# Two-layer mixer block with top-k attention and gathered product-key experts

A Trainium2 kernel in raw Bass, and a series of changes to it. Each change is traced through the code, then its result is given.

A leg runs the mixer part of one 128-row block (projections, a state recurrence, gated and top-k attention, product-key routing) while the expert rows routed earlier are gathered and summed. Pool fetches U and V rows into two eight-slot rings. VectorE takes a dot product per U row, ScalarE applies tanh and writes scaled identities into `diag`, and TensorE multiplies these by the V rows into `py`. VectorE, ScalarE and TensorE interleave this chain with their mixer work by calling `gathered(n)`, which runs steps up to n - 1 that have not yet run. Counting semaphores such as `act_pre`, `act_th`, `w_ready`, `diag_ready`, `mixed` and `dots` order the chain, and every engine obeys its own program order, so the placement of the calls decides whether each count can arrive.

## The inputs

The reference program's inputs, by name, type and shape:

~~~text
x: float32 [1, 512, 1024]
c: float32 [1, 1024]
norm1_g: float32 [2, 1024]
norm2_g: float32 [2, 1024]
w_mod: float32 [2, 1024, 6144]
b_mod: float32 [2, 6144]
w_in: float32 [2, 1024, 1732]
ssm_a_re_log: float32 [2, 16, 64]
ssm_a_im: float32 [2, 16, 64]
ssm_b_re: float32 [2, 16, 64, 16]
ssm_b_im: float32 [2, 16, 64, 16]
ssm_c_re: float32 [2, 16, 16, 64]
ssm_c_im: float32 [2, 16, 16, 64]
ssm_d: float32 [2, 256]
ssm_log_dt: float32 [2, 16]
ssm_w_glu: float32 [2, 256, 256]
ssm_b_glu: float32 [2, 256]
gmlp_w_sp: float32 [2, 4, 128, 128]
gmlp_b_sp: float32 [2, 4, 128]
kv_norm_g: float32 [2, 128]
w_uk: float32 [2, 8, 64, 128]
w_uv: float32 [2, 8, 128, 64]
w_out: float32 [2, 1024, 1024]
peer_w_q: float32 [2, 1024, 1024]
peer_k1: float32 [2, 128, 64]
peer_k2: float32 [2, 128, 64]
peer_u: float32 [2, 16384, 1024]
peer_v: float32 [2, 16384, 1024]
final_g: float32 [1024]
~~~

## The kernel

This version passes the check below. Parts that the changes do not touch are left out, as marked.

~~~python
import math
from contextlib import ExitStack
import concourse.bass as bass
from concourse import mybir
F32 = mybir.dt.float32
I32 = mybir.dt.int32
U32 = mybir.dt.uint32
ALU = mybir.AluOpType
ACT = mybir.ActivationFunctionType
AXX = mybir.AxisListType.X
D = 1024
T = 128
SEQ = 512
NB = SEQ // T
DEPTH = 2
KT = D // 128
EPS = 1e-6
IN_W = 1732
AH, AHD, RANK = 8, 64, 128
IH = 4
TOPK = 128
PH, PK, NKEY = 8, 16, 128
HK = PH * PK
NEXP = NKEY * NKEY
NR = 8
GB = 2
NBAT = HK // GB
AHEAD = NR // GB
LEAD = 2
ND = 4
NEG = -1e30
GONE = -3e38
GELU_A, GELU_S = 0.044715, math.sqrt(2.0 / math.pi)
C_V, C_Q, C_CKV, C_QI, C_KI, C_WI = 512, 768, 1280, 1408, 1664, 1728
GROUPS = [(0, 512), (512, 512), (1024, 512), (1536, IN_W - 1536)]
SHIFT1, SCALE1, GATE1, SHIFT2, SCALE2, GATE2 = range(6)
PACE = {
    "start": [3], "projected": [8, 10, 12, 14], "states": [16], "gated": [18],
    "picked": [20 + (r + 1) * 3 // 4 for r in range(16)],
    "heads": [32 + (h + 1) * 3 // 2 for h in range(8)],
    "values": [45], "x1": [47], "h2": [50], "queries": [50],
    "routing": [52, 54, 56, 57, 59, 61],
}
def upto(stage, i=0):
    return PACE[stage][i]
NAMES = """x_in ss1 h_ready hT_ps hT_sb proj_ps proj_sb ki_cached bu_ps bu_used prods y_ps glu_in glu_th
yg_ready z_ps z_th vn_ready ckvn_ready g_ps mix_ready ckvT_ps ckv_cached sc_ps relu_sb qa_ps qa_sb
lg_ps lg_used nmax exp_done p_ready pt_ps pt_sb o_ps o_sb yc_ps yc_sb out_ps x1_ready ss2 h2_ready
h2T_ps h2T_sb pq_ps pq_sb s_ps top_ready gexp routed chain act_pre act_th w_ready diag_ready dots
mixed xn_ready x_stored x1_loaded x1_saved cc_exp crep_ready e_ready e_ps mod_ps mod_added params c_loaded w_l0 w_l1
gain_in state_re debug""".split()
def build(nc, A, out, debug=None):
    ctx = ExitStack()
    with ctx:
        def sb(name, cols, dt=F32, rows=128):
            return ctx.enter_context(nc.sbuf_tensor(name, [rows, cols], dt))
        def ps(name, cols):
            return ctx.enter_context(nc.psum_tensor(name, [128, cols], F32))
        ringU = [sb(f"ringU{i}", D) for i in range(NR)]
        ringV = [sb(f"ringV{i}", D) for i in range(NR)]
        wring = [sb(f"wring{i}", KT * 512) for i in range(2)]
# ... lines 62 to 69 left out
        CCre, nCre, nCim = sb("CCre", 256), sb("nCre", 256), sb("nCim", 256)
        wglu, wuk, wuv, wsT = sb("wglu", 512), sb("wuk", 512), sb("wuv", 512), sb("wsT", 512)
        kT, kvg, bsp = sb("kT", 128), sb("kvg", 128), sb("bsp", 512, rows=1)
        ckv_all, ckvT_all, kiT_all = sb("ckv_all", 512), sb("ckvT_all", 512), sb("kiT_all", 512)
        nd0 = sb("nd0", 512)
        ident = sb("ident", 128)
        diag = sb("diag", ND * 128)
        ones = sb("ones", 64, rows=1)
        gate_w, gate_g = sb("gate_w", HK), sb("gate_g", HK)
        idx_w, idx_g = sb("idx_w", HK, U32), sb("idx_g", HK, U32)
        val, vix = sb("val", 256), sb("vix", 256, U32)
        cv, cpos = sb("cv", HK), sb("cpos", HK, U32)
        m8 = sb("m8", 8)
# ... lines 83 to 86 left out
        state = sb("state", 16)
        abat, atmp = sb("abat", 2 * GB), sb("atmp", 2 * GB)
        wbat = sb("wbat", 2 * GB)
        py = ps("py", D)
        pj = [ps("pj0", 512), ps("pj1", 512)]
        pw = ps("pw", 4 * 512)
        x_mid = nc.dram_tensor("x_mid", [SEQ, D], F32, kind="Internal").ap()
        x_mix = nc.dram_tensor("x_mix", [SEQ, D], F32, kind="Internal").ap()
        ux = A["peer_u"].rearrange("l e d -> (l e) d")
        vx = A["peer_v"].rearrange("l e d -> (l e) d")
        def col(i, n=1):
            return cols[:, i:i + n]
        SS1, RS1, SS2, RS2, B128, LIMP, PCOL, HALF, ODD = range(9)
        V5, R5, MU, DEN, NM, RD, WSC, DSK, BGH, CACT, EVEN = 9, 14, 19, 23, 31, 39, 47, 51, 53, 55, 63
        S = {n: ctx.enter_context(nc.semaphore(n)) for n in NAMES}
        nums = sorted(s.num for s in S.values())
        assert nums == list(range(nums[0], nums[0] + len(nums)))
        arrive = ctx.enter_context(nc.semaphore("arrive"))
        go = {e: ctx.enter_context(nc.semaphore("go_" + e)) for e in ("pool", "act", "pe", "dve")}
        landU = [ctx.enter_context(nc.semaphore(f"landU{i}")) for i in range(NR)]
        landV = [ctx.enter_context(nc.semaphore(f"landV{i}")) for i in range(NR)]
        consts = ctx.enter_context(nc.semaphore("consts"))
        LAND = 16 * HK // NR
        NPAR = 35
        def meet(eng, name):
            eng.drain().then_inc(arrive, 1)
            eng.wait_ge(go[name], 1)
            eng.sem_inc(go[name], -1)
# ... lines 115 to 128 left out
        def is_first(b):
            return isinstance(b, int) and b == 0
        @block.gpsimd
        def _(pool):
            pool.memset(ident[:, :], 0.0).then_inc(consts, 1)
            pool.memset(ones[:, :], 1.0).then_inc(consts, 1)
            pool.memset(ckv_all[:, :], 0.0).then_inc(consts, 1)
# ... lines 136 to 140 left out
            pool.wait_ge(consts, 8)
            pool.affine_select(out=ident[:, :], in_=ident[:, :], compare_op=ALU.not_equal, fill=1.0,
                               base=0, pattern=[[-1, 128]], channel_multiplier=1).then_inc(consts, 1)
            def leg(l, b, mixers, g, before):
                def rows(ring, land, src, j, freed, idx):
                    for k in range(j * GB, (j + 1) * GB):
                        if k >= NR and g is not None:
                            pool.wait_ge(freed, k - NR + 1)
                        pool.indirect_dma_start(
                            out=ring[k % NR][:, :], out_offset=None, in_=src,
                            in_offset=bass.IndirectOffsetOnAxis(ap=idx[:, k % HK:k % HK + 1], axis=0),
                        ).then_inc(land[k % NR], 16)
                if g is not None:
                    for j in range(AHEAD, AHEAD + LEAD):
                        rows(ringU, landU, ux, j, S["dots"], idx_g)
                    for j in range(AHEAD, NBAT):
                        if j + LEAD < NBAT:
                            rows(ringU, landU, ux, j + LEAD, S["dots"], idx_g)
                        rows(ringV, landV, vx, j, S["mixed"], idx_g)
                if mixers:
                    pool.wait_ge(S["routed"], 1)
                    for j in range(NBAT, NBAT + AHEAD):
                        rows(ringU, landU, ux, j, S["dots"], idx_w)
                    for j in range(NBAT, NBAT + AHEAD):
                        rows(ringV, landV, vx, j, S["mixed"], idx_w)
                meet(pool, "pool")
            legs(pool, leg)
        @block.scalar
        def _(a):
            def leg(l, b, mixers, g, before):
                done = [0]
                def gathered(n):
                    if g is None:
                        return
                    while done[0] < n:
                        j = done[0]
                        if j < NBAT:
                            a.wait_ge(S["act_pre"], j + 1)
                            a.activation(atmp[:, (j % 2) * GB:(j % 2 + 1) * GB], atmp[:, (j % 2) * GB:(j % 2 + 1) * GB],
                                         ACT.Tanh, scale=GELU_S).then_inc(S["act_th"], 1)
                        if j >= 1:
                            a.wait_ge(S["w_ready"], j)
                            for k in range((j - 1) * GB, j * GB):
                                if k >= ND:
                                    a.wait_ge(S["mixed"], k - ND + 1)
                                a.activation(diag[:, (k % ND) * 128:(k % ND + 1) * 128], ident[:, :], ACT.Copy,
                                             scale=wbat[:, k % (2 * GB):k % (2 * GB) + 1]).then_inc(S["diag_ready"], 1)
                        done[0] += 1
                def copy(dst, src, sem):
                    a.activation(dst, src, ACT.Copy).then_inc(S[sem], 1)
                if mixers:
                    if is_first(b):
                        a.wait_ge(S["c_loaded"], 16)
                        a.activation(cols[:, EVEN - 8:EVEN], sm[:, 312:320], ACT.Exp, scale=-1.0).then_inc(S["cc_exp"], 1)
                    a.wait_ge(S["x_in"], 16)
                    if is_first(b):
                        gathered(5)
                        a.wait_ge(S["mod_added"], 24)
                    a.activation(hh[:, :], xs[:, :], ACT.Square, accum_out=col(SS1)).then_inc(S["ss1"], 1)
                    gathered(upto("start"))
                    for n in range(2):
                        a.wait_ge(S["hT_ps"], n + 1)
                        copy(hT[:, n * 512:(n + 1) * 512], pj[n][:, :], "hT_sb")
                    for n in range(4):
# ... lines 205 to 207 left out
                        if n < 3:
                            gathered(upto("projected", n))
                    copy(kiT_all[:, bass.ds(b * T, T)], pj[1][:, 128:256], "ki_cached")
                    gathered(upto("states"))
                    a.wait_ge(S["ckvT_ps"], 1)
                    copy(ckvT_all[:, bass.ds(b * T, T)], pj[1][:, 256:384], "ckv_cached")
                    copy(ckv_all[:, bass.ds(b * T, T)], wk[:, 1664:1792], "ckv_cached")
                    a.wait_ge(S["glu_in"], 1)
                    a.activation(wk[:, 256:512], wk[:, 256:512], ACT.Tanh, scale=GELU_S).then_inc(S["glu_th"], 1)
                    gathered(upto("gated"))
                    a.wait_ge(S["z_ps"], 1)
                    for j in range(2):
# ... lines 220 to 225 left out
                    for n in range(2):
                        a.wait_ge(S["qa_ps"], n + 1)
                        a.activation(hh[:, n * 512:(n + 1) * 512], pj[n][:, :], ACT.Copy,
                                     scale=AHD ** -0.5).then_inc(S["qa_sb"], 1)
                    gathered(upto("picked", 15))
                    def evac_p(h):
                        a.wait_ge(S["pt_ps"], h + 1)
                        if h >= 2:
                            a.wait_ge(S["o_ps"], h - 1)
                        copy(hT[:, (h % 2) * 512:(h % 2 + 1) * 512], pj[h % 2][:, :], "pt_sb")
                        if h in (3, 7):
                            a.wait_ge(S["o_ps"], h + 1)
                            if h == 3:
                                a.wait_ge(S["mix_ready"], 2)
                            copy(pr[:, (h // 4) * 512:(h // 4 + 1) * 512], pw[:, 1024:1536], "o_sb")
                    for h in range(AH):
# ... lines 242 to 246 left out
                        if h >= 1:
                            evac_p(h - 1)
                        gathered(upto("heads", h))
                    evac_p(AH - 1)
                    a.wait_ge(S["yc_ps"], 1)
                    copy(mixT[:, 512:1024], pw[:, 1536:2048], "yc_sb")
                    gathered(upto("values"))
                    a.wait_ge(S["x1_ready"], 2)
                    gathered(upto("x1"))
                    a.activation(wk[:, 1024:2048], xs[:, :], ACT.Square, accum_out=col(SS2)).then_inc(S["ss2"], 1)
                    gathered(upto("h2"))
                    for n in range(2):
                        a.wait_ge(S["h2T_ps"], n + 1)
                        copy(hT[:, n * 512:(n + 1) * 512], pj[n][:, :], "h2T_sb")
                    for n in range(2):
                        a.wait_ge(S["pq_ps"], n + 1)
                        copy(pr[:, n * 512:(n + 1) * 512], pj[n][:, :], "pq_sb")
                        if n == 0:
                            gathered(upto("queries"))
                    gathered(upto("routing", 4))
                    a.wait_ge(S["top_ready"], 1)
                    a.activation(gate_w[:, :], gate_w[:, :], ACT.Exp).then_inc(S["gexp"], 1)
                gathered(NBAT + 1)
                meet(a, "act")
            legs(a, leg)
        @block.tensor
        def _(t):
            t.wait_ge(consts, 9)
            def leg(l, b, mixers, g, before):
                done = [0]
                def gathered(n):
                    if g is None:
                        return
                    while done[0] < n:
                        j = done[0]
                        if j >= 1:
                            for k in range((j - 1) * GB, j * GB):
                                t.wait_ge(S["diag_ready"], k + 1)
                                t.wait_ge(landV[k % NR], before + 16 * (k // NR + 1))
                                for c in range(2):
                                    mm = t.matmul(py[:, c * 512:(c + 1) * 512], diag[:, (k % ND) * 128:(k % ND + 1) * 128],
                                                  ringV[k % NR][:, c * 512:(c + 1) * 512], start=k == 0, stop=k == HK - 1)
                                mm.then_inc(S["mixed"], 1)
                        done[0] += 1
                def turn(dst, src, last=None):
                    m = t.transpose(dst, src, ident[:, :])
                    if last:
                        m.then_inc(S[last], 1)
                wn = [0]
                def weights():
                    n = wn[0]
                    wn[0] += 1
                    t.wait_ge(S[f"w_l{n % 2}"], 16 * (n // 2 + 1))
                    return wring[n % 2]
                if mixers:
                    if is_first(b):
# ... lines 303 to 312 left out
                        for n in range(12):
                            wt = weights()
                            if n >= 2:
                                t.wait_ge(S["mod_added"], n - 1)
                            for k in range(KT):
                                mm = t.matmul(pj[n % 2][:, :], mixT[:, k * 128:(k + 1) * 128], wt[:, k * 512:(k + 1) * 512],
                                              start=k == 0, stop=k == KT - 1)
                            mm.then_inc(S["mod_ps"], 1)
                            gathered(n // 2)
                    gathered(1)
                    t.wait_ge(S["h_ready"], 1)
                    for k in range(KT):
                        turn(pj[k // 4][:, (k % 4) * 128:(k % 4 + 1) * 128], hh[:, k * 128:(k + 1) * 128],
                             "hT_ps" if k % 4 == 3 else None)
                    t.wait_ge(S["hT_sb"], 2)
                    def across(dst, wt, gc, c0, width, last=None):
                        for k in range(KT):
                            mm = t.matmul(dst, wt[:, k * gc + c0:k * gc + c0 + width], hT[:, k * 128:(k + 1) * 128],
                                          start=k == 0, stop=k == KT - 1)
                        return mm
                    def along(dst, wt, gc, c0, width):
                        for k in range(KT):
                            mm = t.matmul(dst, hT[:, k * 128:(k + 1) * 128], wt[:, k * gc + c0:k * gc + c0 + width],
                                          start=k == 0, stop=k == KT - 1)
                        return mm
                    wt = weights()
                    for f in range(4):
                        mm = across(pj[0][:, f * 128:(f + 1) * 128], wt, 512, f * 128, 128)
                    mm.then_inc(S["proj_ps"], 1)
                    gathered(upto("projected", 0) - 1)
                    wt = weights()
                    along(pj[1][:, 0:256], wt, 512, 0, 256)
                    for f in range(2):
                        mm = across(pj[1][:, 256 + f * 128:384 + f * 128], wt, 512, 256 + f * 128, 128)
                    mm.then_inc(S["proj_ps"], 1)
                    t.wait_ge(S["proj_sb"], 1)
                    for ri, BB in enumerate((BBre, BBim)):
                        for j in range(2):
                            for q in range(4):
                                mm = t.matmul(pw[:, q * 512 + ri * 256 + j * 128:q * 512 + ri * 256 + (j + 1) * 128],
                                              BB[32 * q:32 * q + 32, j * 128:(j + 1) * 128],
                                              pr[32 * q:32 * q + 32, j * 128:(j + 1) * 128], start=True, stop=True)
                    mm.then_inc(S["bu_ps"], 1)
                    gathered(upto("projected", 1) - 1)
                    wt = weights()
                    for f in range(2):
                        across(pj[0][:, f * 128:(f + 1) * 128], wt, 512, f * 128, 128)
                    along(pj[0][:, 256:384], wt, 512, 256, 128)
                    across(pj[0][:, 384:512], wt, 512, 384, 128).then_inc(S["proj_ps"], 1)
                    gathered(upto("projected", 2) - 1)
                    wt = weights()
                    gc = GROUPS[3][1]
                    t.wait_ge(S["proj_sb"], 2)
                    across(pj[1][:, 0:128], wt, gc, 0, 128)
                    across(pj[1][0:64, 128:256], wt, gc, 128, 64)
                    across(pj[1][64:128, 128:256], wt, gc, 128, 64)
                    along(pj[1][:, 256:260], wt, gc, 192, 4).then_inc(S["proj_ps"], 1)
                    gathered(upto("projected", 3) - 1)
                    t.wait_ge(S["prods"], 1)
                    t.wait_ge(S["proj_sb"], 3)
# ... lines 373 to 379 left out
                    mm.then_inc(S["y_ps"], 1)
                    gathered(upto("states") - 1)
                    t.wait_ge(S["vn_ready"], 1)
                    t.wait_ge(S["ki_cached"], 1)
# ... lines 384 to 390 left out
                    turn(pj[1][:, 256:384], wk[:, 1664:1792], "ckvT_ps")
                    gathered(upto("gated") - 1)
                    t.wait_ge(S["yg_ready"], 1)
                    for jo in range(2):
# ... lines 395 to 416 left out
                    def logits(h):
                        if h >= 2:
                            t.wait_ge(S["lg_used"], h - 1)
                        q = hh[:, (h % 2) * 512 + (h // 2) * 128:(h % 2) * 512 + (h // 2 + 1) * 128]
                        t.matmul(pw[:, (h % 2) * 512:(h % 2 + 1) * 512], q, ckvT_all[:, :],
                                 start=True, stop=True).then_inc(S["lg_ps"], 1)
                    def values(h):
                        t.wait_ge(S["p_ready"], h + 1)
                        if h >= 2:
# ... lines 426 to 436 left out
                    for h in range(AH):
                        logits(h)
                        if h >= 1:
                            values(h - 1)
                        gathered(upto("heads", h) - 1)
                    values(AH - 1)
                    t.wait_ge(S["o_sb"], 2)
                    for h in range(AH):
                        mm = t.matmul(pw[64 * (h % 2):64 * (h % 2) + 64, 1536 + (h // 2) * 128:1664 + (h // 2) * 128],
                                      wuv[:, h * 64:(h + 1) * 64], pr[:, h * 128:(h + 1) * 128], start=True, stop=True)
                    mm.then_inc(S["yc_ps"], 1)
                    gathered(upto("values") - 1)
                    t.wait_ge(S["yc_sb"], 1)
                    for n in range(2):
                        wt = weights()
                        for k in range(KT):
                            mm = t.matmul(pj[n][:, :], mixT[:, k * 128:(k + 1) * 128], wt[:, k * 512:(k + 1) * 512],
                                          start=k == 0, stop=k == KT - 1)
                        mm.then_inc(S["out_ps"], 1)
                    gathered(upto("h2") - 1)
                    t.wait_ge(S["h2_ready"], 1)
                    for k in range(KT):
                        turn(pj[k // 4][:, (k % 4) * 128:(k % 4 + 1) * 128], hh[:, k * 128:(k + 1) * 128],
                             "h2T_ps" if k % 4 == 3 else None)
                    t.wait_ge(S["h2T_sb"], 2)
                    for n in range(2):
                        wt = weights()
                        for f in range(4):
                            mm = across(pj[n][:, f * 128:(f + 1) * 128], wt, 512, f * 128, 128)
                        mm.then_inc(S["pq_ps"], 1)
                        if n == 0:
                            gathered(upto("queries") - 1)
                    t.wait_ge(S["pq_sb"], 2)
                    for half in range(2):
                        for f in range(PH):
                            mm = t.matmul(pw[:, (half * 8 + f) * 128:(half * 8 + f + 1) * 128], pr[64 * half:64 * half + 64, f * 128:(f + 1) * 128],
                                          kT[64 * half:64 * half + 64, :], start=True, stop=True)
                    mm.then_inc(S["s_ps"], 1)
                    gathered(upto("routing", 4) - 1)
                gathered(NBAT + 1)
                meet(t, "pe")
            legs(t, leg)
        @block.vector
        def _(v):
# ... lines 481 to 491 left out
            def leg(l, b, mixers, g, before):
                done, chained = [0], [0]
                def link(ins):
                    chained[0] += 1
                    ins.then_inc(S["chain"], 1)
                    v.wait_ge(S["chain"], chained[0])
                def note(ins):
                    chained[0] += 1
                    ins.then_inc(S["chain"], 1)
                def settled():
                    v.wait_ge(S["chain"], chained[0])
                def weigh(j):
                    v.wait_ge(S["act_th"], j + 1)
                    s = slice((j % 2) * GB, (j % 2 + 1) * GB)
                    link(v.scalar_tensor_tensor(wbat[:, s], atmp[:, s], 1.0, abat[:, s], ALU.add, ALU.mult))
                    v.tensor_tensor(wbat[:, s], wbat[:, s], gate_g[:, j * GB:(j + 1) * GB], ALU.mult).then_inc(S["w_ready"], 1)
                def gathered(n):
                    if g is None:
                        return
                    while done[0] < n:
                        j = done[0]
                        if j < NBAT:
                            s = slice((j % 2) * GB, (j % 2 + 1) * GB)
                            for k in range(j * GB, (j + 1) * GB):
                                v.wait_ge(landU[k % NR], before + 16 * (k // NR + 1))
                                c = k % (2 * GB)
                                v.tensor_tensor_reduce(out=ringU[k % NR][:, :], in0=ringU[k % NR][:, :], in1=h2g[:, :],
                                                       scale=1.0, scalar=0.0, op0=ALU.mult, op1=ALU.add,
                                                       accum_out=abat[:, c:c + 1]).then_inc(S["dots"], 1)
                            v.wait_ge(S["dots"], (j + 1) * GB)
                            link(v.tensor_tensor(atmp[:, s], abat[:, s], abat[:, s], ALU.mult))
                            link(v.tensor_scalar(atmp[:, s], atmp[:, s], GELU_A, 1.0, ALU.mult, ALU.add))
                            v.tensor_tensor(atmp[:, s], atmp[:, s], abat[:, s], ALU.mult).then_inc(S["act_pre"], 1)
                        if j >= 1:
                            if j >= 3:
                                v.wait_ge(S["diag_ready"], (j - 2) * GB)
                            weigh(j - 1)
                        done[0] += 1
                def rsqrt(dst, src, bits):
                    tmp = bits.bitcast(F32)
                    link(v.tensor_scalar(bits, src.bitcast(I32), 1, None, ALU.logical_shift_right))
                    link(v.tensor_scalar(dst.bitcast(I32), bits, -1.0, float(0x5f3759df), ALU.mult, ALU.add))
                    for _ in range(3):
                        link(v.tensor_tensor(tmp, dst, dst, ALU.mult))
                        link(v.tensor_tensor(tmp, tmp, src, ALU.mult))
                        link(v.tensor_scalar(tmp, tmp, -0.5, 1.5, ALU.mult, ALU.add))
                        link(v.tensor_tensor(dst, dst, tmp, ALU.mult))
                def sm8(i):
                    return sm[:, i * 8:(i + 1) * 8]
# ... lines 541 to 556 left out
                def parameters():
# ... lines 558 to 641 left out
                    def by8(x):
                        return x.unsqueeze(2).broadcast_to([128, 8, 16])
                    def v3(x):
                        return x.rearrange("p (m h) -> p m h", m=8)
# ... lines 646 to 676 left out
                    link(v.memset(wsT[64:128, :].rearrange("p (h t) -> p h t", h=4)[:, :, 0:64], 0.0))
                    link(v.tensor_scalar(cols[:, BGH:BGH + 2], cols[:, BGH:BGH + 2], 0.5, None, ALU.mult))
                    link(v.memset(state[:, :], 0.0))
                    link(v.memset(col(B128), 0.0))
                    link(v.tensor_scalar(col(LIMP), col(HALF), 64.0, 64.0, ALU.mult, ALU.add))
                    link(v.tensor_tensor(col(LIMP), col(LIMP), col(PCOL), ALU.subtract))
                    gathered(0)
                    for n in range(12):
                        v.wait_ge(S["mod_ps"], n + 1)
                        v.tensor_tensor(modb[:, n * 512:(n + 1) * 512], modb[:, n * 512:(n + 1) * 512], pj[n % 2][:, :],
                                        ALU.add).then_inc(S["mod_added"], 1)
                        gathered(n // 2)
                    v.wait_ge(S["mod_added"], 12)
                    for i, gain in ((SCALE1, hh), (SCALE2, hT)):
                        m = modb[:, i * D:(i + 1) * D]
                        v.scalar_tensor_tensor(m, m, 1.0, gain[:, :], ALU.add, ALU.mult).then_inc(S["mod_added"], 6)
                    v.wait_ge(S["mod_added"], 24)
                def mod(i, c0=0, n=D):
                    return modb[:, i * D + c0:i * D + c0 + n]
                def normed(ss, rs, scale, shift, ready):
                    link(v.tensor_scalar(col(ss), col(ss), 1.0 / D, EPS, ALU.mult, ALU.add))
                    rsqrt(col(rs), col(ss), it[:, 2:3])
                    link(v.scalar_tensor_tensor(hh[:, :], xs[:, :], col(rs), mod(scale), ALU.mult, ALU.mult))
                    v.tensor_tensor(hh[:, :], hh[:, :], mod(shift), ALU.add).then_inc(S[ready], 1)
                def mixer():
                    if is_first(b):
                        parameters()
                    else:
                        link(v.tensor_scalar(col(B128), col(B128), 128.0, None, ALU.add))
                        link(v.tensor_scalar(col(LIMP), col(LIMP), 128.0, None, ALU.add))
                    gathered(2)
                    v.wait_ge(S["ss1"], 1)
                    normed(SS1, RS1, SCALE1, SHIFT1, "h_ready")
                    gathered(upto("projected", 1))
                    v.wait_ge(S["bu_ps"], 1)
                    pq = pw[:, :].rearrange("p (q r x) -> p q r x", q=4, r=2)
                    bre, bim = pq[:, :, 0, :], pq[:, :, 1, :]
                    def q4(x):
                        return x.rearrange("p (q x) -> p q x", q=4)
# ... lines 716 to 724 left out
                    link(v.tensor_tensor(t3, t3, t4, ALU.subtract))
                    gathered(upto("projected", 2))
                    for m in range(8):
                        ms = slice(m * 128, (m + 1) * 128)
# ... lines 729 to 731 left out
                    settled()
                    gathered(upto("projected", 3))
                    note(v.tensor_tensor(t1, t2, cosT[:, :], ALU.mult))
                    note(v.tensor_tensor(t3, t4, sinT[:, :], ALU.mult))
# ... lines 736 to 738 left out
                    def last(x):
                        return x.rearrange("p (m t) -> p m t", m=8)[:, :, T - 1]
# ... lines 741 to 745 left out
                    def h4(x):
                        return x.rearrange("p (h d) -> p h d", h=4)
                    def bc4(x):
                        return x.unsqueeze(2).broadcast_to([128, 4, 64])
# ... lines 750 to 795 left out
                    for r in range(TOPK // 8):
                        link(v.max(val[:, 0:8], sc))
                        link(v.match_replace(sc, val[:, 0:8], sc, GONE))
                        gathered(upto("picked", r))
                    link(v.tensor_scalar(D_, sc, -2e38, NEG, ALU.is_gt, ALU.mult))
                    link(v.tensor_tensor(D_, D_, nd, ALU.add))
                    def scale_p(h):
                        v.wait_ge(S["exp_done"], h + 1)
                        link(v.reciprocal(col(RD + h), col(DEN + h)))
                        P = wk[:, 3072 + (h % 2) * 512:3584 + (h % 2) * 512]
                        v.tensor_scalar(P, P, col(RD + h), None, ALU.mult).then_inc(S["p_ready"], 1)
                    for h in range(AH):
# ... lines 808 to 810 left out
                        L = wk[:, 2048 + (h % 2) * 512:2560 + (h % 2) * 512]
# ... lines 812 to 815 left out
                        if h >= 1:
                            scale_p(h - 1)
                        gathered(upto("heads", h))
                    scale_p(AH - 1)
                    gathered(upto("values"))
                    for n in range(2):
                        v.wait_ge(S["out_ps"], n + 1)
                        ns = slice(n * 512, (n + 1) * 512)
                        link(v.tensor_tensor(wk[:, ns], pj[n][:, :], mod(GATE1, n * 512, 512), ALU.mult))
                        v.tensor_tensor(xs[:, ns], xs[:, ns], wk[:, ns], ALU.add).then_inc(S["x1_ready"], 1)
                    v.wait_ge(S["x1_ready"], 2)
                    gathered(upto("x1"))
                    v.wait_ge(S["ss2"], 1)
                    normed(SS2, RS2, SCALE2, SHIFT2, "h2_ready")
                    gathered(upto("h2"))
                    v.wait_ge(S["s_ps"], 1)
                    s16 = pw[:, :].rearrange("p (f n) -> p f n", f=16)
                    r16 = wk[:, 2048:4096].rearrange("p (f n) -> p f n", f=16)
                    v16 = val[:, :].rearrange("p (f k) -> p f k", f=16)
                    i16 = vix[:, :].rearrange("p (f k) -> p f k", f=16)
                    for f in range(16):
                        note(v.max(v16[:, f, 0:8], s16[:, f, :]))
                    settled()
                    for f in range(16):
                        note(v.max_index(i16[:, f, 0:8], v16[:, f, 0:8], s16[:, f, :]))
                        note(v.match_replace(r16[:, f, :], v16[:, f, 0:8], s16[:, f, :], GONE))
                        if f % 8 == 7:
                            gathered(upto("routing", f // 8))
                    settled()
                    for f in range(16):
                        note(v.max(v16[:, f, 8:16], r16[:, f, :]))
                    settled()
                    for f in range(16):
                        note(v.max_index(i16[:, f, 8:16], v16[:, f, 8:16], r16[:, f, :]))
                    settled()
                    gathered(upto("routing", 2))
                    cand = wk[:, 0:2048].rearrange("p (h a b) -> p h a b", h=8, a=16)
                    va = val[:, 0:128].unsqueeze(2).broadcast_to([128, 128, 16]).rearrange("p (h a) b -> p h a b", h=8)
                    vb2 = val[:, 128:256].rearrange("p (h b) -> p h b", h=8).unsqueeze(2).broadcast_to([128, 8, 16, 16])
                    for h in range(PH):
                        note(v.tensor_tensor(cand[:, h], va[:, h], vb2[:, h], ALU.add))
                    settled()
# ... lines 858 to 862 left out
                        note(v.max(cv8[:, h, 0:8], c8[:, h, :]))
                    settled()
                    for h in range(PH):
                        note(v.max_index(cp8[:, h, 0:8], cv8[:, h, 0:8], c8[:, h, :]))
                        note(v.match_replace(d8[:, h, :], cv8[:, h, 0:8], c8[:, h, :], GONE))
                    settled()
                    gathered(upto("routing", 3))
                    for h in range(PH):
                        note(v.max(cv8[:, h, 8:16], d8[:, h, :]))
                    settled()
                    for h in range(PH):
                        note(v.max_index(cp8[:, h, 8:16], cv8[:, h, 8:16], d8[:, h, :]))
                    settled()
                    gathered(upto("routing", 4))
                    gw8 = gate_w[:, :].rearrange("p (h k) -> p h k", h=8)
                    v.tensor_tensor(gw8, cv8, cv8[:, :, 0:1].broadcast_to([128, 8, 16]), ALU.subtract).then_inc(S["top_ready"], 1)
                    pa, pb = hT[:, 768:896].bitcast(I32), hT[:, 896:1024].bitcast(I32)
                    af, bf, ixf = hT[:, 0:128], hT[:, 128:256], hT[:, 256:512]
                    e1, e2 = hT[:, 512:640], hT[:, 640:768]
                    cpi = cpos[:, :].bitcast(I32)
# ... lines 883 to 891 left out
                    for src, half, dst in ((af, 0, e1), (bf, 1, e2)):
                        link(v.tensor_tensor(eq, src.unsqueeze(2).broadcast_to([128, 128, 16]),
                                             iota16[:, :].unsqueeze(1).broadcast_to([128, 128, 16]), ALU.is_equal))
                        keys = ixf[:, half * 128:(half + 1) * 128].rearrange("p (h a) -> p h a", h=8)
                        link(v.tensor_tensor(eq4, eq4, keys.unsqueeze(2).broadcast_to([128, 8, 16, 16]), ALU.mult))
                        link(v.tensor_reduce(dst, eq, AXX, ALU.add))
                        gathered(upto("routing", 5))
                    link(v.tensor_scalar(e1, e1, float(NKEY), float(l * NEXP), ALU.mult, ALU.add))
                    link(v.tensor_tensor(e1, e1, e2, ALU.add))
                    link(v.tensor_copy(idx_w[:, :], e1))
                    v.wait_ge(S["gexp"], 1)
                    link(v.tensor_reduce(cols[:, V5:V5 + 8], gw8, AXX, ALU.add))
                    link(v.reciprocal(cols[:, V5:V5 + 8], cols[:, V5:V5 + 8]))
# ... lines 905 to 907 left out
                if mixers:
                    mixer()
                gathered(NBAT + 1)
                if g is not None:
                    v.wait_ge(S["mixed"], HK)
                    v.wait_ge(S["x1_loaded"], 16)
                    link(v.tensor_tensor(wk[:, 0:D], py[:, :], g2g[:, :], ALU.mult))
                    if g[0] < DEPTH - 1:
                        v.tensor_tensor(wk[:, D:2 * D], wk[:, 0:D], wk[:, 3 * D:4 * D], ALU.add).then_inc(S["xn_ready"], 1)
# ... lines 917 to 936 left out
            def bcast(row, n=128):
                return row.partition_broadcast(n)
# ... lines 939 to 942 left out
                def weights(src, c0, width):
                    n = wn[0]
                    wn[0] += 1
                    if n >= 2:
                        sem, count = users[n - 2]
                        sp.wait_ge(S[sem], count)
                    sp.dma_start(wring[n % 2][:, 0:KT * width].rearrange("p (k c) -> p k c", k=KT),
                                 src.rearrange("(k p) c -> p k c", p=128)[:, :, c0:c0 + width]).then_inc(S[f"w_l{n % 2}"], 16)
                def par(dst, src):
                    sp.dma_start(dst, src, allow_slow_non_contiguous=True).then_inc(S["params"], 16)
                    npar[0] += 1
# ... lines 954 to 1027 left out
_INS = ["x", "c", "norm1_g", "norm2_g", "w_mod", "b_mod", "w_in", "ssm_a_re_log", "ssm_a_im", "ssm_b_re",
# ... lines 1029 to 1031 left out
DEBUG = None
def kernel(**inputs):
# ... lines 1034 to 1038 left out
    for name in _INS:
        a = np.ascontiguousarray(inputs[name])
        arrays[f"in_{name}"] = a
        A[name] = nc.dram_tensor(f"in_{name}", a.shape, mybir.dt.from_np(a.dtype), kind="ExternalInput").ap()
    out = nc.dram_tensor("out", (1, SEQ, D), F32, kind="ExternalOutput").ap()
# ... lines 1044 to 1047 left out
~~~

## The check

Each version is built for the chip and then run in the instruction-level simulator with its race detector on. The run must end, and the outputs must be finite and agree with the reference within bounds. A version can fail by a data race (a PSUM bank conflict among them), a semaphore race, a deadlock, NaN or inf, wrong values, a read of memory that it has not written, or a refusal by the build. The simulator fills memory that was never written with NaN and refuses most reads of bytes that still belong to an earlier tile.

## Change 1, to the kernel above

~~~diff
--- before.py
+++ after.py
@@ -35,7 +35,7 @@
 GROUPS = [(0, 512), (512, 512), (1024, 512), (1536, IN_W - 1536)]
 SHIFT1, SCALE1, GATE1, SHIFT2, SCALE2, GATE2 = range(6)
 PACE = {
-    "start": [3], "projected": [8, 10, 12, 14], "states": [16], "gated": [18],
+    "start": [6], "projected": [8, 10, 12, 14], "states": [16], "gated": [18],
     "picked": [20 + (r + 1) * 3 // 4 for r in range(16)],
     "heads": [32 + (h + 1) * 3 // 2 for h in range(8)],
     "values": [45], "x1": [47], "h2": [50], "queries": [50],
@@ -194,7 +194,7 @@
                         a.activation(cols[:, EVEN - 8:EVEN], sm[:, 312:320], ACT.Exp, scale=-1.0).then_inc(S["cc_exp"], 1)
                     a.wait_ge(S["x_in"], 16)
                     if is_first(b):
-                        gathered(5)
+                        gathered(2)
                         a.wait_ge(S["mod_added"], 24)
                     a.activation(hh[:, :], xs[:, :], ACT.Square, accum_out=col(SS1)).then_inc(S["ss1"], 1)
                     gathered(upto("start"))
~~~

The change has ScalarE run `gathered(2)` instead of `gathered(5)` before its `mod_added` wait in a first block, and raises `PACE["start"]` from 3 to 6. Two things are to be checked: whether VectorE's `gathered(n // 2)` finds every `act_th` increment it needs before `mod_added` reaches 24, and whether ScalarE's `gathered(upto("start"))` finds its `mixed` counts in every block before TensorE waits on `hT_sb`.

VectorE's last `gathered(n // 2)` is `gathered(5)`, whose step 4 needs `act_th` 4, while ScalarE's `gathered(2)` posts 2. With a gather pending, block 0 would already lock when TensorE's `gathered(3)` at n = 6 asks for `diag_ready` 3, since ScalarE posts 2 and parks on `mod_added`. No rows are routed before the opening block 0, so `g` is None there and `gathered` returns at once. Block 1, which is not `is_first`, meets the other place first.

There TensorE runs only `gathered(1)` before `t.wait_ge(S["hT_sb"], 2)`. Step 0 issues no matmul, so `mixed` is 0. ScalarE posts `ss1` and enters `gathered(6)`; steps 1 and 2 fill the four `diag` slots with k = 0 to 3. VectorE supplies `act_pre` 4 and `w_ready` 3, and step 3 reaches k = 4, where `a.wait_ge(S["mixed"], k - ND + 1)` asks for 1.

TensorE's first `mixed` increment lies after its `hT_sb` wait. Both `hT_sb` copies lie after ScalarE's `gathered(upto("start"))`. Each engine waits for the other.

Verdict: it deadlocks.

Result: the version deadlocked.

~~~text
DeadlockException: Deadlock detected!
simulate(): machine quiescent with 8 timeline(s) still parked — deadlock:
  Core 0: PE waits for ACT, ACT waits for PE.
  The program has branches, so an instruction said to be still to come may never run.
  Core 0: PE is stuck at I-6999 (EventSemaphore, just before kernel.py:330): hT_sb (Sem104) is 0 and must be >= 2. ACT I-4324 (Activation, kernel.py:190) would add 1, but comes 10 instructions after I-4306, where ACT is stuck; 5 more instructions would add to it.
  Core 0: ACT is stuck at I-4306 (Activation, kernel.py:186): mixed (Sem156) is 0 and must be >= 1. PE I-7041 (Matmult, kernel.py:287) would add 1, but comes 35 instructions after I-6999, where PE is stuck; 511 more instructions would add to it.
[cut]
~~~

## Change 2, to the kernel above

~~~diff
--- before.py
+++ after.py
@@ -23,11 +23,9 @@
 HK = PH * PK
 NEXP = NKEY * NKEY
 NR = 8
-GB = 2
+GB = 4
 NBAT = HK // GB
 AHEAD = NR // GB
-LEAD = 2
-ND = 4
 NEG = -1e30
 GONE = -3e38
 GELU_A, GELU_S = 0.044715, math.sqrt(2.0 / math.pi)
@@ -35,11 +33,11 @@
 GROUPS = [(0, 512), (512, 512), (1024, 512), (1536, IN_W - 1536)]
 SHIFT1, SCALE1, GATE1, SHIFT2, SCALE2, GATE2 = range(6)
 PACE = {
-    "start": [3], "projected": [8, 10, 12, 14], "states": [16], "gated": [18],
-    "picked": [20 + (r + 1) * 3 // 4 for r in range(16)],
-    "heads": [32 + (h + 1) * 3 // 2 for h in range(8)],
-    "values": [45], "x1": [47], "h2": [50], "queries": [50],
-    "routing": [52, 54, 56, 57, 59, 61],
+    "start": [3], "projected": [4, 5, 6, 7], "states": [8], "gated": [9],
+    "picked": [10 + (r + 1) * 6 // 16 for r in range(16)],
+    "heads": [16 + (3 * h + 1) // 4 for h in range(8)],
+    "values": [22], "x1": [23], "h2": [25], "queries": [25],
+    "routing": [26, 27, 28, 28, 29, 30],
 }
 def upto(stage, i=0):
     return PACE[stage][i]
@@ -73,7 +71,7 @@
         ckv_all, ckvT_all, kiT_all = sb("ckv_all", 512), sb("ckvT_all", 512), sb("kiT_all", 512)
         nd0 = sb("nd0", 512)
         ident = sb("ident", 128)
-        diag = sb("diag", ND * 128)
+        diag = sb("diag", GB * 128)
         ones = sb("ones", 64, rows=1)
         gate_w, gate_g = sb("gate_w", HK), sb("gate_g", HK)
         idx_w, idx_g = sb("idx_w", HK, U32), sb("idx_g", HK, U32)
@@ -151,11 +149,10 @@
                             in_offset=bass.IndirectOffsetOnAxis(ap=idx[:, k % HK:k % HK + 1], axis=0),
                         ).then_inc(land[k % NR], 16)
                 if g is not None:
-                    for j in range(AHEAD, AHEAD + LEAD):
-                        rows(ringU, landU, ux, j, S["dots"], idx_g)
+                    rows(ringU, landU, ux, AHEAD, S["dots"], idx_g)
                     for j in range(AHEAD, NBAT):
-                        if j + LEAD < NBAT:
-                            rows(ringU, landU, ux, j + LEAD, S["dots"], idx_g)
+                        if j + 1 < NBAT:
+                            rows(ringU, landU, ux, j + 1, S["dots"], idx_g)
                         rows(ringV, landV, vx, j, S["mixed"], idx_g)
                 if mixers:
                     pool.wait_ge(S["routed"], 1)
@@ -181,9 +178,9 @@
                         if j >= 1:
                             a.wait_ge(S["w_ready"], j)
                             for k in range((j - 1) * GB, j * GB):
-                                if k >= ND:
-                                    a.wait_ge(S["mixed"], k - ND + 1)
-                                a.activation(diag[:, (k % ND) * 128:(k % ND + 1) * 128], ident[:, :], ACT.Copy,
+                                if k >= GB:
+                                    a.wait_ge(S["mixed"], k - GB + 1)
+                                a.activation(diag[:, (k % GB) * 128:(k % GB + 1) * 128], ident[:, :], ACT.Copy,
                                              scale=wbat[:, k % (2 * GB):k % (2 * GB) + 1]).then_inc(S["diag_ready"], 1)
                         done[0] += 1
                 def copy(dst, src, sem):
@@ -194,7 +191,7 @@
                         a.activation(cols[:, EVEN - 8:EVEN], sm[:, 312:320], ACT.Exp, scale=-1.0).then_inc(S["cc_exp"], 1)
                     a.wait_ge(S["x_in"], 16)
                     if is_first(b):
-                        gathered(5)
+                        gathered(2)
                         a.wait_ge(S["mod_added"], 24)
                     a.activation(hh[:, :], xs[:, :], ACT.Square, accum_out=col(SS1)).then_inc(S["ss1"], 1)
                     gathered(upto("start"))
@@ -284,7 +281,7 @@
                                 t.wait_ge(S["diag_ready"], k + 1)
                                 t.wait_ge(landV[k % NR], before + 16 * (k // NR + 1))
                                 for c in range(2):
-                                    mm = t.matmul(py[:, c * 512:(c + 1) * 512], diag[:, (k % ND) * 128:(k % ND + 1) * 128],
+                                    mm = t.matmul(py[:, c * 512:(c + 1) * 512], diag[:, (k % GB) * 128:(k % GB + 1) * 128],
                                                   ringV[k % NR][:, c * 512:(c + 1) * 512], start=k == 0, stop=k == HK - 1)
                                 mm.then_inc(S["mixed"], 1)
                         done[0] += 1
@@ -318,8 +315,8 @@
                                 mm = t.matmul(pj[n % 2][:, :], mixT[:, k * 128:(k + 1) * 128], wt[:, k * 512:(k + 1) * 512],
                                               start=k == 0, stop=k == KT - 1)
                             mm.then_inc(S["mod_ps"], 1)
-                            gathered(n // 2)
-                    gathered(1)
+                            gathered(n // 4)
+                    gathered(2)
                     t.wait_ge(S["h_ready"], 1)
                     for k in range(KT):
                         turn(pj[k // 4][:, (k % 4) * 128:(k % 4 + 1) * 128], hh[:, k * 128:(k + 1) * 128],
@@ -680,12 +677,12 @@
                     link(v.memset(col(B128), 0.0))
                     link(v.tensor_scalar(col(LIMP), col(HALF), 64.0, 64.0, ALU.mult, ALU.add))
                     link(v.tensor_tensor(col(LIMP), col(LIMP), col(PCOL), ALU.subtract))
-                    gathered(0)
+                    gathered(1)
                     for n in range(12):
                         v.wait_ge(S["mod_ps"], n + 1)
                         v.tensor_tensor(modb[:, n * 512:(n + 1) * 512], modb[:, n * 512:(n + 1) * 512], pj[n % 2][:, :],
                                         ALU.add).then_inc(S["mod_added"], 1)
-                        gathered(n // 2)
+                        gathered(n // 4)
                     v.wait_ge(S["mod_added"], 12)
                     for i, gain in ((SCALE1, hh), (SCALE2, hT)):
                         m = modb[:, i * D:(i + 1) * D]
@@ -704,7 +701,7 @@
                     else:
                         link(v.tensor_scalar(col(B128), col(B128), 128.0, None, ALU.add))
                         link(v.tensor_scalar(col(LIMP), col(LIMP), 128.0, None, ALU.add))
-                    gathered(2)
+                    gathered(1)
                     v.wait_ge(S["ss1"], 1)
                     normed(SS1, RS1, SCALE1, SHIFT1, "h_ready")
                     gathered(upto("projected", 1))
~~~

The change doubles `GB` to 4, removes `LEAD` and `ND`, sizes `diag` by `GB`, and rescales `PACE` and the `gathered` calls to 32 batches. Two things are to be checked: whether TensorE can raise `mixed` far enough for each ScalarE refill of the four-slot `diag`, and whether ScalarE's `gathered(2)` before `mod_added` supplies the `act_th` that VectorE's `gathered(n // 4)` awaits.

With `GB` = 4, ScalarE's step j writes `diag` for k = 4j - 4 to 4j - 1, each from k = 4 on after `a.wait_ge(S["mixed"], k - GB + 1)`. Its `gathered(n)` thus needs `mixed` 4(n - 2), which TensorE's `gathered(n - 1)` posts using entries ScalarE wrote one step earlier. TensorE's 2 stands before `hT_sb` for `start` 3; its 3, 4 and 5 serve ScalarE's 4, 5 and 6; its 7, 8, 21 and 28 serve 8, 9, 22 and 29, and its 24 serves both 23 and 25. In the head loop TensorE's call is one below ScalarE's of the same iteration, and its 15 ahead of the loop serves `picked` 16. Every refill therefore has its count.

In a first block ScalarE's `gathered(2)` posts `act_th` 2 and `diag_ready` 4. VectorE's `gathered(n // 4)` ends at `gathered(2)`, whose step 1 needs `act_th` 1 and itself posts `act_pre` 2 and `w_ready` 1. TensorE's `gathered(2)` at n = 8 needs `diag_ready` 4. The twelve additions and two increments of 6 make 24.

Before `s_ps`, `h2` and `queries` are both 25, so ScalarE's call between the `pq_sb` copies has no step left and cannot hold them back.

Verdict: it passes the check.

Result: the version passed the check.

## Change 3, to the kernel above

~~~diff
--- before.py
+++ after.py
@@ -38,8 +38,8 @@
     "start": [3], "projected": [8, 10, 12, 14], "states": [16], "gated": [18],
     "picked": [20 + (r + 1) * 3 // 4 for r in range(16)],
     "heads": [32 + (h + 1) * 3 // 2 for h in range(8)],
-    "values": [45], "x1": [47], "h2": [50], "queries": [50],
-    "routing": [52, 54, 56, 57, 59, 61],
+    "values": [45], "x1": [47], "h2": [49], "queries": [51, 52],
+    "routing": [54, 55, 57, 58, 60, 62],
 }
 def upto(stage, i=0):
     return PACE[stage][i]
@@ -258,11 +258,12 @@
                     for n in range(2):
                         a.wait_ge(S["h2T_ps"], n + 1)
                         copy(hT[:, n * 512:(n + 1) * 512], pj[n][:, :], "h2T_sb")
+                    gathered(upto("queries", 0))
                     for n in range(2):
                         a.wait_ge(S["pq_ps"], n + 1)
                         copy(pr[:, n * 512:(n + 1) * 512], pj[n][:, :], "pq_sb")
                         if n == 0:
-                            gathered(upto("queries"))
+                            gathered(upto("queries", 1))
                     gathered(upto("routing", 4))
                     a.wait_ge(S["top_ready"], 1)
                     a.activation(gate_w[:, :], gate_w[:, :], ACT.Exp).then_inc(S["gexp"], 1)
@@ -453,19 +454,19 @@
                             mm = t.matmul(pj[n][:, :], mixT[:, k * 128:(k + 1) * 128], wt[:, k * 512:(k + 1) * 512],
                                           start=k == 0, stop=k == KT - 1)
                         mm.then_inc(S["out_ps"], 1)
-                    gathered(upto("h2") - 1)
+                    gathered(upto("x1") - 1)
                     t.wait_ge(S["h2_ready"], 1)
                     for k in range(KT):
                         turn(pj[k // 4][:, (k % 4) * 128:(k % 4 + 1) * 128], hh[:, k * 128:(k + 1) * 128],
                              "h2T_ps" if k % 4 == 3 else None)
+                    gathered(upto("h2") - 1)
                     t.wait_ge(S["h2T_sb"], 2)
                     for n in range(2):
                         wt = weights()
                         for f in range(4):
                             mm = across(pj[n][:, f * 128:(f + 1) * 128], wt, 512, f * 128, 128)
                         mm.then_inc(S["pq_ps"], 1)
-                        if n == 0:
-                            gathered(upto("queries") - 1)
+                        gathered(upto("queries", n) - 1)
                     t.wait_ge(S["pq_sb"], 2)
                     for half in range(2):
                         for f in range(PH):
@@ -827,7 +828,7 @@
                     gathered(upto("x1"))
                     v.wait_ge(S["ss2"], 1)
                     normed(SS2, RS2, SCALE2, SHIFT2, "h2_ready")
-                    gathered(upto("h2"))
+                    gathered(upto("queries", 1) + 1)
                     v.wait_ge(S["s_ps"], 1)
                     s16 = pw[:, :].rearrange("p (f n) -> p f n", f=16)
                     r16 = wk[:, 2048:4096].rearrange("p (f n) -> p f n", f=16)
~~~

The change re-spaces `PACE` from `h2` through `routing`, splits `queries` in two, and moves the `gathered` calls around `h2T_sb` and `pq_ps`. Two things are to be checked: whether TensorE raises `mixed` far enough for ScalarE's `gathered(upto("h2"))` before waiting on `h2T_sb`, and whether VectorE's `gathered(upto("queries", 1) + 1)` gets its `act_th` and `landU` counts before `s_ps`.

ScalarE's step j fills k = 2j - 2 and 2j - 1, each from k = 4 on waiting for `mixed` at k - 3, so `gathered(49)` ends by asking for 92. TensorE's `gathered(46)` gives 90, which covers the 88 of ScalarE's `gathered(47)` and lets `ss2`, then `h2_ready`, be posted. After the turns TensorE runs `gathered(48)`: step 46 uses `diag_ready` 92, already posted, and makes `mixed` 92; step 47 uses 94, which ScalarE's step 47 posts after a `mixed` wait of 90. VectorE's steps 47 and 48, in its call after `h2_ready`, give `act_pre` 49 and `w_ready` 48, so ScalarE finishes and reaches its `h2T_sb` copies.

VectorE's call is `gathered(53)`, whose step 52 waits for `act_th` 52 and `diag_ready` 100. ScalarE's `gathered(51)` and `gathered(52)` post both, fed by VectorE's own `act_pre` 52 and `w_ready` 51. They need `mixed` 96 and 98; TensorE's `gathered(50)` after the first `pq_ps` gives 98.

For `landU`, Pool's rows of batch 52 need `dots` 98, posted by VectorE's step 48, and follow V batch 49, which needs `mixed` 92. So `pq_sb` reaches 2 and `s_ps` follows. In the routing ScalarE and VectorE both stop at 60 before `top_ready`, and the `act_th` 61 that VectorE's `gathered(62)` asks comes from ScalarE's last call, after a `top_ready` that VectorE has already posted.

Verdict: it passes the check.

Result: the version passed the check.
